# A change to a kernel

A Trainium2 kernel in raw Bass. Each change is traced through the code before it is run; then its result is given, and at the end why.

## The inputs

From the reference program:

~~~python
D_MODEL = 1024
BATCH = 1
SEQ = 256
DEPTH = 2
GRID_W = 64
CTX_LEN = 256
N_HEADS = D_MODEL // 128
HEAD_DIM = 64
V_DIM = 2 * HEAD_DIM
QK_WIDTH = N_HEADS * 2 * HEAD_DIM
V_WIDTH = N_HEADS * V_DIM
F_GROUPS = 4
F_WIDTH = D_MODEL // 2
F_GROUP_DIM = F_WIDTH // F_GROUPS
IN_WIDTH = 2 * QK_WIDTH + V_WIDTH + F_WIDTH
Q_BLOCK = 128
ROPE_THETA = 10000.0
ROPE_AXIS_DIM = HEAD_DIM // 2
ROPE_HALF = ROPE_AXIS_DIM // 2
ATTN_SCALE = HEAD_DIM ** -0.5
N_EXPERTS = 16
N_GROUPS = 4
EXPERTS_PER_GROUP = N_EXPERTS // N_GROUPS
TOP_K = 2
D_EXPERT = D_MODEL // 2
EPS = 1e-6
kernel_name = "hybrid_diffattn_fourier_groupmoe_dit"
_drawn_inputs = setup_inputs
def setup_inputs(seed: int = 0) -> dict:
    key = jax.random.key(seed)
    ks = jax.random.split(key, 24)
    f32 = jnp.float32
    L, D = DEPTH, D_MODEL
    nrm = lambda k, shape, s: jax.random.normal(k, shape, f32) * s
    return {
        "x": nrm(ks[0], (BATCH, SEQ, D), 1.0),
        "c": nrm(ks[1], (BATCH, D), 1.0),
        "ctx": nrm(ks[2], (BATCH, CTX_LEN, D), 1.0),
        "c_ctx": nrm(ks[3], (D,), 1.0),
        "w_ada": nrm(ks[4], (L, D, 6 * D), 0.5 * D ** -0.5),
        "b_ada": nrm(ks[5], (L, 6 * D), 0.02),
        "g_norm1": 1.0 + nrm(ks[6], (L, D), 0.02),
        "w_in": nrm(ks[7], (L, D, IN_WIDTH), D ** -0.5),
        "lam_qk": nrm(ks[8], (L, 4, HEAD_DIM), 0.1),
        "g_subln": 1.0 + nrm(ks[9], (L, V_DIM), 0.02),
        "w_attn_out": nrm(ks[10], (L, V_WIDTH, D), V_WIDTH ** -0.5),
        "w_four_out": nrm(ks[11], (L, F_WIDTH, D), F_WIDTH ** -0.5),
        "w_gate": nrm(ks[12], (L, D, 2 * D), D ** -0.5),
        "b_gate": nrm(ks[13], (L, 2 * D), 0.02),
        "w_out": nrm(ks[14], (L, D, D), D ** -0.5),
        "g_norm2": 1.0 + nrm(ks[15], (L, D), 0.02),
        "w_router": nrm(ks[16], (D, N_EXPERTS), D ** -0.5),
        "b_router": nrm(ks[17], (N_EXPERTS,), 0.01),
        "w_e_gate": nrm(ks[18], (L, N_EXPERTS, D, D_EXPERT), D ** -0.5),
        "w_e_up": nrm(ks[19], (L, N_EXPERTS, D, D_EXPERT), D ** -0.5),
        "w_e_down": nrm(ks[20], (L, N_EXPERTS, D_EXPERT, D), D_EXPERT ** -0.5),
        "g_final": 1.0 + nrm(ks[21], (D,), 0.02),
    }
def setup_inputs(seed=0):
    import zlib
    import numpy as np
    out = dict(_drawn_inputs(seed))
    spreads = {}
    factors = {'g_norm1': 4.028, 'lam_qk': 3.019, 'g_subln': 3.098, 'b_gate': 4.179, 'g_final': 2.75}
    for name, (base, spread) in spreads.items():
        noise = np.random.default_rng([zlib.crc32(name.encode()), seed]).standard_normal(out[name].shape)
        drawn = base * np.exp(spread * noise) if base else spread * noise
        out[name] = __import__('jax').numpy.asarray(drawn.astype(out[name].dtype))
    for name, factor in factors.items():
        out[name] = (out[name] * factor).astype(out[name].dtype)
    return out
~~~

## The kernel

This version passes the check below. Parts that the changes do not touch are left out, as marked.

~~~python
import math
from contextlib import ExitStack
import numpy as np
import concourse.bass as bass
from concourse import mybir
F32 = mybir.dt.float32
F32R = mybir.dt.float32r
I32 = mybir.dt.int32
U32 = mybir.dt.uint32
ACT = mybir.ActivationFunctionType
ALU = mybir.AluOpType
AX = mybir.AxisListType
P = 128
D = 1024
KT = D // P
T = 512
SEQ = 256
DEPTH = 2
# ... lines 19 to 22 left out
NE = 16
# ... lines 24 to 28 left out
CK = 2
CW = 512
RAW = 8
SPL = 4
AG = 6 * D // CW
# ... lines 34 to 38 left out
WS = 4
BANKS = 7
# ... lines 41 to 46 stand in the diff
V_ROWS = 105
C_ID, C_ONE, C_TRI = 0, 128, 256
# ... lines 49 to 56 left out
def constants():
# ... lines 58 to 64 left out
    axis, half, j = d // 32, (d % 32) // 16, d % 16
# ... lines 66 to 80 left out
    for k in range(4):
        t[:, C_TOK + 2 * k:C_TOK + 2 * k + 2] = (k * P + p - FAR)[:, None]
    t[:, C_ROW] = p
    t[:, C_SLOT] = p % HC
    t[:, C_ROW2] = 2 * (p % HC) + p // HC
# ... lines 86 to 88 left out
            + [("V", 0), ("V", 1), ("GA", 0), ("GA", 1), ("WA", 0), ("WA", 1), ("WO", 0), ("WO", 1)])
def stream_of(layer):
# ... lines 91 to 99 stand in the diff
def build(nc, x, c, ctx_tok, c_ctx, w_ada, b_ada, g_norm1, w_in, lam_qk, g_subln, w_attn_out,
          w_four_out, w_gate, b_gate, w_out, g_norm2, w_router, b_router, w_e_gate, w_e_up,
# ... lines 102 to 110 left out
    def view(name, shape, dt, offset):
        return nc.alloc_sbuf_tensor_at(name, shape, dt, offset=offset)
    KB = 1024
# ... lines 114 to 118 left out
    rX, rH, rQ, rV, rG = place(16 * KB), place(32 * KB), place(32 * KB), place(16 * KB), place(32 * KB)
    X = view("x_feat", [P, KT, T], F32, rX)
# ... lines 121 to 125 left out
    O = view("o_tok", [P, 4, HEADS, P], F32, rH)
# ... lines 127 to 145 left out
    ytile = view("ytile", [P, 2, D], F32, rQ + 16 * KB)
    zrow = view("zrow", [P, D], F32, rQ + 28 * KB)
    ring16 = view("ring16", [P, 16, CK, CW], F32, o_raw)
    ring8 = view("ring8", [P, RING - 16, CK, CW], F32, rH)
    xT1 = view("xT1", [P, 2, KT, P], F32, rQ + 8 * KB)
    sg1 = view("sg1", [P, 2, DE // 2], F32, rQ + 16 * KB)
    he1 = view("he1", [P, 2, DE // 2], F32, rQ + 18 * KB)
    heT1 = view("heT1", [P, 2, 2, P], F32, rQ + 20 * KB)
    ytile1 = view("ytile1", [P, 2, CW], F32, rQ + 22 * KB)
# ... lines 155 to 160 stand in the diff
    ot32 = view("ot32", [P, 2, T], F32, rV)
    sg = view("sg", [P, DE], F32, rV)
# ... lines 163 to 168 left out
    Y = view("dft_y", [P, 2, FG, 2, 2 * P], F32, rG + 16 * KB)
    rt = view("rope_t", [P, 2, SEQ], F32, rG + 16 * KB)
# ... lines 171 to 177 stand in the diff
    fhT = view("fhT", [P, KE, P], F32, rH + 6 * KB)
    y2 = view("y2", [P, 4, D], F32, rG + 16 * KB)
# ... lines 180 to 182 left out
    def small(name, shape, dt=F32):
        return view(name, shape, dt, place(int(np.prod(shape[1:])) * 4))
    vrow = view("vrow", [P, P], F32, rV)
    vrow1 = view("vrow1", [P, P], F32, rV + KB)
    vec = [small(f"vec{i}", [P, V_ROWS]) for i in range(DEPTH)]
    mod = [small(f"mod{i}", [P, 48, 2]) for i in range(DEPTH)]
# ... lines 189 to 210 left out
    zss = small("zss", [P, 3, 2])
# ... lines 212 to 227 left out
    ta = passing("ta", [P, 4, NE])
    tb = passing("tb", [P, 4, NE])
    tm = passing("tm", [P, 4])
    oh1 = passing("oh1", [P, 4, NE])
    oh2 = passing("oh2", [P, 4, NE])
    asg = passing("asg", [P, 5, NE])
    w12 = passing("w12", [P, 2, 4])
    wsum = passing("wsum", [P, 4])
    gates = small("gates", [P, 2, 4])
# ... lines 237 to 239 left out
    mrank = view("mrank", [P, 4, NE], F32, rV + 12 * KB)
    start_f = passing("start_f", [P, NE])
# ... lines 242 to 247 stand in the diff
    row_of = small("row_of", [P, NE], U32)
    most_f = passing("most_f", [P, 1])
    past = passing("past", [P, NE])
    most = small("most", [P, 1], I32)
    ps = es.enter_context(nc.psum_tensor("ps", [P, 8, 512], F32))
    ROWS = 2 * T + 4 * P
    xkeep = nc.dram_tensor("xkeep", (P, KT * T), F32).ap()
    hbuf = nc.dram_tensor("hbuf", (T, D), F32).ap()
    hsort = nc.dram_tensor("hsort", (ROWS, D), F32).ap()
    ybuf = nc.dram_tensor("ybuf", (ROWS, D), F32).ap()
    yhalf = nc.dram_tensor("yhalf", (2 * ROWS, CW), F32).ap()
    yrows = [ybuf, yhalf.rearrange("(r q) n -> r (q n)", q=2)]
    def sem(name):
        return es.enter_context(nc.semaphore(name))
# ... lines 262 to 267 left out
    filled, pad_out = sem("filled"), sem("pad_out")
# ... lines 269 to 278 left out
    n_std, aff_ready, ids_done, ids_out = sem("n_std"), sem("aff_ready"), sem("ids_done"), sem("ids_out")
    lam_in, lam_s, lam_e = sem("lam_in"), sem("lam_s"), sem("lam_e")
    a_s, a_neg, a_exp, a_comb, a_tr, a_trc, a_pv, a_oc = (
        sem(f"a_{k}") for k in ("s", "neg", "exp", "comb", "tr", "trc", "pv", "oc"))
    o_ss, o_std, o_nrm, ot_h, ot_l, m_f, m_h, m_l = per_layer(
        "o_ss", "o_std", "o_nrm", "ot_h", "ot_l", "m_f", "m_h", "m_l")
    rt_asg, rt_loc, h_out, y_free, f_sort = per_layer("rt_asg", "rt_loc", "h_out", "y_free", "f_sort")
    e_out = [[sem(f"e_out_{i}_{j}") for j in range(2)] for i in range(DEPTH)]
    picked = sem("picked")
    e_in = [sem("e_in_a"), sem("e_in_b")]
    r_in = raw_in + [sem(f"r_in{k}") for k in range(RAW, RING)]
    r_used, l_t, l_c = sem("r_used"), sem("l_t"), sem("l_c")
    e_xt, e_xh, e_xl, e_sig, e_he, e_ht, e_hh, e_hl, e_ya, e_yd = (
        sem(f"e_{k}") for k in ("xt", "xh", "xl", "sig", "he", "ht", "hh", "hl", "ya", "yd"))
    u_in, u_t, u_xa, u_xb, u_sg, u_he, u_ht, u_hc, u_y = e_in, e_xt, e_xh, e_xl, e_sig, e_he, e_ht, e_hl, e_ya
# ... lines 294 to 301 stand in the diff
    tiles = [[0, 1, 2, 3], [2, 3]]
    items = [[(h, q) for h in range(HEADS) for q in tiles[i]] for i in range(DEPTH)]
    first_item = [0, len(items[0])]
    keys = lambda q: SEQ if q < 2 else T
    def w_chunk(w, k0, n0):
        return w[k0 * P:(k0 + CK) * P, n0:n0 + CW].rearrange("(k p) n -> p k n", p=P)
# ... lines 308 to 324 left out
    r_done = lambda kind, e: r_place[(kind, e, 3)] + 1
# ... lines 326 to 345 left out
    add_tile(("vec", 0), "dve")
# ... lines 347 to 350 left out
            add_tile(("vec", 1), "dve")
# ... lines 352 to 410 left out
        before = exp0[0] // WS if slot(n) < WS else 0
        v = 16 * (before + (n - exp0[0]) // RAW + 1)
        return v if it is None else v + it * (16 * (per // RAW))
    def load(sp, n, src, it=None, per=0):
# ... lines 415 to 421 left out
        for ch in range(4):
# ... lines 423 to 436 left out
    def split_hi(act, n, it=None, per=0):
# ... lines 438 to 440 left out
        act.activation(whi(n), raw[:, slot(n), :, :], ACT.Copy).then_inc(hi_ready, 1)
    def split_lo(dve, n, it=None, per=0):
        dve.wait_ge(hi_ready, scaled(n + 1, it, per))
        dve.tensor_tensor(wlo(n), raw[:, slot(n), :, :], whi(n).bitcast(F32), ALU.subtract).then_inc(lo_ready, 1)
    def product(pe, acc, sh, sl, mh, ml, first, last):
# ... lines 446 to 451 stand in the diff
        return ps[:, b0:b0 + nb, 0:4 * cap].rearrange("p b (k t) -> p b k t", k=4)
    def spread(ap, shape):
        return ap.to_broadcast(shape)
    def load_vectors(eng, i):
        rows = [(V_C, c[0], 8), (V_C + 8, c_ctx, 8), (V_BADA, b_ada[i], 48), (V_G1, g_norm1[i], 8),
                (V_G2, g_norm2[i], 8), (V_BG, b_gate[i], 16), (V_SUB, g_subln[i], 1), (V_GF, g_final, 8)]
        for r, src, k in rows:
            eng.dma_start((vrow, vrow1)[i][r:r + k, :], src.rearrange("(k p) -> k p", p=P)).then_inc(vec_in[i], 16)
    block = es.enter_context(nc.Block())
    @block.sync
    def _(sp):
        sp.dma_start(cst[:, 0:C_TRI], consts[:, 0:C_TRI]).then_inc(cst_in, 16)
        for s_, src in enumerate((ctx_tok, x)):
            sp.dma_start(tok0[:, 2 * s_:2 * s_ + 2, :], src[0].rearrange("(t p) n -> p t n", p=P)).then_inc(tok_in, 16)
        load_vectors(sp, 0)
        first4 = stream_of(0)[:WS]
        for n, (s, ch) in enumerate(first4):
            load(sp, n, chunk_of(0, s, ch))
        sp.dma_start(cst[:, C_TRI:], consts[:, C_TRI:]).then_inc(cst2_in, 16)
        for i in range(DEPTH):
# ... lines 472 to 476 left out
            def weights(n, w, e, it=None):
                for ch in range(4):
                    if w is w_e_down:
                        src = w[i, e, ch * P:(ch + 1) * P, :].rearrange("p (h n) -> p h n", h=2)
                    else:
                        src = w[i, e, CK * ch * P:CK * (ch + 1) * P, :].rearrange("(p k) n -> p k n", k=CK)
# ... lines 483 to 494 left out
            else:
                for n, (kind, e, ch) in enumerate(r_stream):
# ... lines 497 to 504 left out
                    if kind == "d":
                        src = w_e_down[i, e, ch * P:(ch + 1) * P, :].rearrange("p (h n) -> p h n", h=2)
                    else:
                        src = (w_e_gate if kind == "g" else w_e_up)[i, e, CK * ch * P:CK * (ch + 1) * P, :].rearrange(
# ... lines 509 to 512 left out
            nt = len(tiles[i])
# ... lines 514 to 537 left out
        sp.wait_ge(out_done, 32)
    @block.gpsimd
    def _(pool):
        pool.memset(cond[:, :, :], 0.0).then_inc(filled, 1)
        pool.memset(epst[:, :], EPS).then_inc(filled, 1)
        pool.memset(zrow[:, :], 0.0).then_inc(filled, 1)
        for b in range(5):
            load_ada(pool, b)
            if b == 0:
                load_vectors(pool, 1)
                pool.dma_start(lamv[:, :, :], lam_qk.rearrange("(a l) m d -> a (l m) d", a=1)
                               .to_broadcast([P, 4 * DEPTH, HD])).then_inc(lam_in, 16)
                pool.dma_start(wr[:, :, :], w_router.rearrange("(k p) n -> p k n", p=P)).then_inc(small_in, 16)
                pool.dma_start(brb[:, :], b_router.rearrange("(a n) -> a n", a=1).to_broadcast([P, NE])).then_inc(small_in, 16)
        pool.wait_ge(filled, 3)
        pool.wait_ge(n_lo, KT)
        for r in range(T // P, ROWS // P):
            pool.dma_start(hsort[r * P:(r + 1) * P, :], zrow[:, :]).then_inc(pad_out, 16)
        for i in range(DEPTH):
            if i == 0:
                for b in range(5, AG):
                    load_ada(pool, b)
            wait_all_emptied(pool, (i, "n1"))
            pool.wait_ge(roped[i], 1)
            pool.dma_start(xkeep, X[:, :, :].rearrange("p k t -> p (k t)")).then_inc(x_kept[i], 16)
# ... lines 563 to 567 left out
            pool.dma_start(X[:, :, :].rearrange("p k t -> p (k t)"), xkeep).then_inc(x_back[i], 16)
            cap = CAP[i]
            if i == 0:
                pool.sem_inc(y_free[i], 2)
                def fetch(e):
                    if e >= 2:
                        pool.wait_ge(e_xt, NE * i + e - 1)
                    pool.indirect_dma_start(xg[0:cap, e % 2, :], None, hbuf,
                                            bass.IndirectOffsetOnAxis(ap=ids[0:cap, e:e + 1], axis=0),
                                            bounds_check=T - 1, oob_is_err=False).then_inc(e_in[e % 2], 16)
                def store(e):
# ... lines 579 to 583 left out
                    pool.indirect_dma_start(ybuf, bass.IndirectOffsetOnAxis(ap=row_of[0:cap, e:e + 1], axis=0),
                                            ytile[0:cap, e % 2, :], None,
                                            bounds_check=ROWS - 1, oob_is_err=False).then_inc(e_out[i][e % 2], 16)
# ... lines 587 to 598 left out
            else:
                def fetch(p):
                    if p >= 2:
                        pool.wait_ge(u_t, NE + p - 1)
                    pool.indirect_dma_start(xg[:, p % 2, :], None, hbuf, bass.IndirectOffsetOnAxis(ap=ids[:, p:p + 1], axis=0),
                                            bounds_check=T - 1, oob_is_err=False).then_inc(u_in[p % 2], 16)
                def store(e):
                    pool.wait_ge(u_y, NE + e + 1)
                    pool.indirect_dma_start(yhalf, bass.IndirectOffsetOnAxis(ap=row_of[:, e:e + 1], axis=0),
                                            ytile1[:, e % 2, :], None,
                                            bounds_check=2 * ROWS - 1, oob_is_err=False).then_inc(e_out[i][e % 2], 16)
                pool.wait_ge(h_out[i], 16 * len(tiles[i]))
                wait_emptied(pool, (i, "ids", 0))
                fetch(0)
                fetch(1)
# ... lines 614 to 625 stand in the diff
                    pool.wait_ge(pad_out, 16 * (ROWS // P - T // P))
                for t in tiles[i]:
                    pool.dma_start(y1[:, t, :], hbuf[t * P:(t + 1) * P, :]).then_inc(f_sort[i], 16)
                pool.wait_ge(f_sort[i], 16 * len(tiles[i]))
                for s in range(2):
                    for t in tiles[i]:
                        pool.indirect_dma_start(hsort, bass.IndirectOffsetOnAxis(ap=loc[:, s, t:t + 1], axis=0),
                                                y1[:, t, :], None).then_inc(f_sort[i], 16)
# ... lines 634 to 643 stand in the diff
            take_tile(pe, ("vec", i))
            pe.wait_ge(vec_in[i], 16 * 8)
            pe.transpose(bank(("vec", i))[:, 0:V_ROWS], src[0:V_ROWS, :], ident[0:V_ROWS, 0:V_ROWS]).then_inc(tile_done, 1)
        pe.wait_ge(cst_in, 16)
        pe.wait_ge(tok_in, 32)
        for k in range(KT):
            take_tile(pe, ("x0", k))
            for t in range(4):
                m = pe.transpose(bank(("x0", k))[:, t * P:(t + 1) * P], tok0[:, t, k * P:(k + 1) * P], ident)
            m.then_inc(tile_done, 1)
        turn_vectors(0, vrow)
        def ada_chunk(b, ch):
            layer, g = ADA_GROUPS[b]
            part = ada_part_of(b)
# ... lines 658 to 808 left out
        for i in range(DEPTH):
# ... lines 810 to 960 left out
            def turn_hidden1(e):
                pe.wait_ge(u_he, NE + e + 1)
                if e:
                    pe.wait_ge(u_hc, NE + e)
                for c_ in range(2):
                    m = pe.transpose(ps[:, 2, c_ * P:(c_ + 1) * P], he1[:, e % 2, c_ * P:(c_ + 1) * P], ident)
                m.then_inc(u_ht, 1)
            def down1(e):
                pe.wait_ge(u_hc, NE + e + 1)
                if e >= 2:
                    pe.wait_ge(u_y, NE + e - 1)
                for ch in range(4):
                    n = r_place[("d", e, ch)]
                    pe.wait_ge(r_in[n % RING], r_base(n) + 16 * (n // RING + 1))
                    for q in range(2):
                        m = pe.matmul(ps[HC * q:HC * (q + 1), 3 + e % 2, :],
                                      heT1[:, e % 2, ch % 2, HC * (ch // 2):HC * (ch // 2 + 1)], r_slot(n)[:, q, :],
                                      start=ch == 0, stop=ch == 3, skip_group_check=True)
                    m.then_inc(r_used, 1)
# ... lines 980 to 990 stand in the diff
                    into_hidden(nb + 8 * e, e, 0)
                    later_ids(1 + 2 * e)
# ... lines 993 to 1012 left out
            else:
# ... lines 1014 to 1034 stand in the diff
                    for k in range(KT):
                        m = pe.transpose(ps[:, 4 + k // 4, (k % 4) * P:(k % 4 + 1) * P], xg[:, 0, k * P:(k + 1) * P], ident)
                    m.then_inc(f_pe[i], 1)
                    pe.wait_ge(f_dve[i], r * 5 + 1)
# ... lines 1039 to 1043 left out
                    pe.wait_ge(f_dve[i], r * 5 + 3)
# ... lines 1045 to 1047 left out
                    pe.wait_ge(f_dve[i], r * 5 + 4)
# ... lines 1049 to 1066 left out
    def _(act):
# ... lines 1068 to 1084 left out
        def norm_apply(name, c0, scale, bias, split):
            o, os = KT * norms[name], KT * (norms[name] // 2)
            for k in range(KT):
# ... lines 1088 to 1091 left out
                dst = hf[:, k % 2] if split else h2T[:, k]
# ... lines 1093 to 1099 left out
        def empty_ada(part):
            act.wait_ge(ada_used, 4 * ADA_PARTS[part])
            act.activation(ada_row[part][:, :], ps[:, 7, 0:AC], ACT.Copy).then_inc(ada_rows, 1)
        def empty_step(i, s):
# ... lines 1104 to 1106 left out
            for t in range(4):
                key = (i, kind, s[1], t)
                b = 4 * s[1] + t
                if kind == "WA":
                    act.wait_ge(m_f[i], b + 1)
                    act.activation(Hhi[:, b, c0:T], G[:, b, c0:T], ACT.Copy).then_inc(m_h[i], 1)
                    continue
                wait_tile(act, key)
                if kind == "F":
                    m = act.activation(FT[:, t, c0:T], bank(key)[:, c0:T], ACT.Copy)
                elif kind == "QK":
                    cc = 0 if s[1] >= 2 else c0
                    if i == 0 and b == 0:
                        act.wait_ge(pad_out, 16 * (ROWS // P - T // P))
                    m = act.activation(QK[:, b, cc:T], bank(key)[:, cc:T], ACT.Copy)
                elif kind == "V":
                    m = act.activation(V[:, t, s[1] * CW:(s[1] + 1) * CW], bank(key)[:, :], ACT.Copy)
                else:
                    off = V_BG + (0 if kind == "GA" else 8) + b
                    if kind == "GA" and b == 0:
                        act.wait_ge(roped[i], 2 * HEADS)
                    m = act.activation((GA if kind == "GA" else G)[:, b, c0:T], bank(key)[:, c0:T], ACT.Sigmoid,
                                       bias=vec[i][:, off:off + 1])
                m.then_inc(free_act, 1)
        def attention(i):
# ... lines 1132 to 1134 left out
            for j in range(len(its) + 4):
                if j == len(its):
                    warm(ACT.Sqrt)
                if j < len(its):
# ... lines 1139 to 1142 left out
                    for m_ in range(2):
                        act.activation(E[:, b, m_, 0:keys(q)], ps[:, 2 * b + m_, 0:keys(q)], ACT.Exp,
                                       bias=aneg[:, b, m_:m_ + 1], scale=ATT_SCALE,
                                       accum_out=asum[:, b, m_:m_ + 1]).then_inc(a_exp, 1)
# ... lines 1147 to 1166 left out
            for h in range(HEADS):
# ... lines 1168 to 1171 left out
                act.activation(ot32[:, h % 2, col0[i]:T], bank(key)[:, col0[i]:T], ACT.Identity,
                               scale=gsub[:, 0:1]).then_inc(free_act, 1)
# ... lines 1174 to 1192 left out
        for ch in range(4):
# ... lines 1194 to 1199 left out
        for i in range(DEPTH):
# ... lines 1201 to 1228 left out
            t0, key = tiles[i][0], (i, "tk")
# ... lines 1230 to 1258 left out
            def hidden_hi(e):
                act.wait_ge(e_ht, cb + e + 1)
                act.activation(turned(hehi, cap), turned_ps(6, 1, cap), ACT.Copy).then_inc(e_hh, 1)
            def result(n, e, j, it=None):
                act.wait_ge(w_used, scaled(n, it, 24))
                act.wait_ge(y_free[i], e + 1)
                act.activation(ytile[0:cap, j, 0:CW], ps[0:cap, 2, :], ACT.Copy).then_inc(e_ya, 1)
            def tokens_a(p):
                act.wait_ge(u_t, NE + p + 1)
                if p >= 2:
                    act.wait_ge(r_used, r_done("u", 2 * p - 3))
                act.activation(xT1[:, p % 2, 0:4, :].rearrange("p k t -> p (k t)"), ps[:, 5, :], ACT.Copy).then_inc(u_xa, 1)
            def gated1(e):
                act.wait_ge(r_used, r_done("g", e))
# ... lines 1273 to 1283 stand in the diff
                act.wait_ge(h_out[i], 16 * len(tiles[i]))
                tokens_hi(0)
                splits(nb + 4, 4)
                act.wait_ge(rt_loc[i], 1)
# ... lines 1288 to 1310 left out
            else:
                tokens_a(0)
                for e in range(NE):
# ... lines 1314 to 1329 stand in the diff
                    act.wait_ge(f_pe[i], r * 4 + 2)
                    act.activation(fsg[:, :], ps[:, 0, :], ACT.Sigmoid).then_inc(f_act[i], 1)
# ... lines 1332 to 1342 stand in the diff
    def _(dve):
        chain = [0]
        def link(ins):
            chain[0] += 1
            ins.then_inc(dve_chain, 1)
            dve.wait_ge(dve_chain, chain[0])
        def stt(o, a, s, b, op0, op1):
            return dve.scalar_tensor_tensor(out=o, in0=a, scalar=s, in1=b, op0=op0, op1=op1)
# ... lines 1351 to 1366 left out
        def adaln(part, i, g0, g1, done):
# ... lines 1368 to 1371 left out
            for ct in range(2):
                for half in range(2):
                    sums = bank(key)[:, ct * P:(ct + 1) * P].rearrange("p (k h g s) -> p h g s k", k=2, h=2, s=2)
                    ins = dve.tensor_reduce(m.rearrange("p (g c) s -> p g c s", c=4)[:, :, 2 * half + ct, :],
# ... lines 1376 to 1379 left out
            ins = dve.tensor_tensor(m, m, spread(bias, [P, b1 - b0, 2]), ALU.add)
            for sc, blk, g in ((sc1[i], 8, V_G1), (sc2[i], 32, V_G2)):
                if b0 <= blk < b1:
                    link(ins)
                    ins = stt(sc[:, :, :], mod[i][:, blk:blk + 8, :], 1.0,
                              spread(vec[i][:, g:g + 8].unsqueeze(2), [P, KT, 2]), ALU.add, ALU.mult)
            ins.then_inc(done, 1)
        def empty_step(i, s, half=1):
# ... lines 1388 to 1417 left out
            elif kind == "WO":
                if s[1] == 0:
                    dve.wait_ge(small_in, 32)
                    for st in range(2):
                        ins = dve.tensor_tensor(wrs[:, :, st, :], wr[:, :, :], spread(sc2[i][:, :, st:st + 1], [P, KT, NE]), ALU.mult)
# ... lines 1423 to 1494 left out
        def route(i):
# ... lines 1496 to 1511 left out
            for m_, (a_, b_) in enumerate([(0, 1), (0, 2), (0, 3), (1, 2), (1, 3), (2, 3)]):
                ins = dve.tensor_tensor(v(pr)[:, :, :, m_], s4[:, :, :, a_], s4[:, :, :, b_], ALU.add)
# ... lines 1514 to 1534 left out
        def experts_tokens(i):
            t0, nt = tiles[i][0], len(tiles[i])
# ... lines 1537 to 1572 left out
        def places(i):
            t0, nt = tiles[i][0], len(tiles[i])
# ... lines 1575 to 1583 left out
            link(dve.tensor_tensor(v(pos), rank[:, t0:4, :], spread(start_f[:, :].unsqueeze(1), [P, nt, NE]), ALU.add))
            for s, oh in enumerate((oh1, oh2)):
                link(dve.tensor_tensor(v(ta), v(oh), v(pos), ALU.mult))
                link(dve.tensor_reduce(loc_f[:, s, t0:], v(ta), AX.X, ALU.add))
            slot_of = C_ROW if i == 0 else C_SLOT
            link(dve.tensor_scalar(past[:, :], count, cst[:, slot_of:slot_of + 1], 4.0 * FAR, ALU.is_le, ALU.mult))
            if i == 0:
                stt(row_of[:, :], start_f[:, :], cst[:, C_ROW:C_ROW + 1], past[:, :], ALU.add, ALU.add)
# ... lines 1592 to 1597 stand in the diff
        def empty_vectors(i):
            wait_tile(dve, ("vec", i))
            dve.tensor_copy(vec[i][:, :], bank(("vec", i))[:, 0:V_ROWS]).then_inc(free_dve, 1)
        for k in range(0, KT, 2):
            wait_tile(dve, ("x0", k))
            dve.tensor_copy(X[:, k, :], bank(("x0", k))).then_inc(free_dve, 1)
        empty_vectors(0)
        wait_emptied(dve, ("vec", 0))
        dve.wait_ge(cond_sig, 1)
        dve.wait_ge(filled, 3)
        dve.tensor_tensor(cond[:, :, C0:C0 + 2].rearrange("p k s -> p s k"), csig[:, :].rearrange("p (s k) -> p s k", s=2),
                          vec[0][:, V_C:V_C + 16].rearrange("p (s k) -> p s k", s=2), ALU.mult).then_inc(cond_ready, 1)
        norm_inverse("n1_0", 0)
        for ch in range(4):
# ... lines 1612 to 1621 left out
        for i in range(DEPTH):
# ... lines 1623 to 1665 left out
            def result(n, e, j, it=None):
                dve.wait_ge(w_used, scaled(n, it, 24))
                dve.wait_ge(y_free[i], e + 1)
                dve.tensor_copy(ytile[0:cap, j, CW:D], ps[0:cap, 3, :]).then_inc(e_yd, 1)
            def tokens_b(p):
                dve.wait_ge(u_t, NE + p + 1)
                if p >= 2:
                    dve.wait_ge(r_used, r_done("u", 2 * p - 3))
                dve.tensor_copy(xT1[:, p % 2, 4:8, :].rearrange("p k t -> p (k t)"), ps[:, 6, :]).then_inc(u_xb, 1)
            def hidden1(e):
                dve.wait_ge(r_used, r_done("u", e))
# ... lines 1677 to 1679 left out
                dve.tensor_tensor(he1[:, e % 2, :], ps[:, 1, 0:DE // 2], sg1[:, e % 2, :], ALU.mult).then_inc(u_he, 1)
            def hidden_copy(e):
                dve.wait_ge(u_ht, NE + e + 1)
# ... lines 1683 to 1688 stand in the diff
                later_picks(1)
                splits(nb + 6, 2)
# ... lines 1691 to 1719 left out
                result(n + 8, NE - 1, 1)
            else:
# ... lines 1722 to 1733 stand in the diff
                    dve.wait_ge(f_pe[i], r * 4 + 1)
                    dve.tensor_copy(xT32[:, :, :].rearrange("p k t -> p (k t)"),
                                    ps[:, 4:6, :].rearrange("p b n -> p (b n)")).then_inc(f_dve[i], 1)
                    dve.wait_ge(f_act[i], r + 1)
                    dve.tensor_tensor(fgu[:, :], ps[:, 0, :], fsg[:, :], ALU.mult).then_inc(f_dve[i], 1)
                    dve.wait_ge(f_dve[i], r * 5 + 2)
                    dve.tensor_tensor(fhe[:, :], ps[:, 1, :], fgu[:, :], ALU.mult).then_inc(f_dve[i], 1)
                    dve.wait_ge(f_pe[i], r * 4 + 3)
# ... lines 1742 to 1747 stand in the diff
                dve.wait_ge(y_in[t], 32 * (i + 1 if t >= 2 else 1))
                link(dve.tensor_scalar(y1[:, t, :], y1[:, t, :], gates[:, 0, t:t + 1], None, ALU.mult))
                stt(y2[:, t, :], y2[:, t, :], gates[:, 1, t:t + 1], y1[:, t, :], ALU.mult, ALU.add).then_inc(y_sum[i], 1)
            parts = [p for p in streams if p[0] >= col0[i]]
            for k in range(KT):
                key = (i, "yT", k)
                wait_tile(dve, key)
                for a_, b_, cd in parts:
# ... lines 1756 to 1772 stand in the diff
        "w_e_down", "g_final"]
def kernel(**inputs):
# ... lines 1775 to 1788 left out
~~~

## The check

Each version is built for the chip and then run in the instruction-level simulator with its race detector on. The run must end, and the outputs must be finite and agree with the reference within bounds. A version can fail by a data race, a semaphore race, a deadlock, NaN or inf, wrong values, a read of memory that it has not written, or a refusal by the build. The simulator fills memory that was never written with NaN and refuses most reads of bytes that still belong to an earlier tile.

## Change 1, to the kernel above

~~~diff
--- before.py
+++ after.py
@@ -41,6 +41,8 @@
 EXP_CHUNKS = 12
 CAP = (128, 64)
 HC = 64
+HELD = NE - 2
+ROWSTEPS = 10
 RING = 24
 FAR = 1024
 V_BADA, V_G1, V_G2, V_BG, V_SUB, V_GF, V_C = 0, 48, 56, 64, 80, 81, 89
@@ -91,9 +93,10 @@
     return [(s, ch) for s in steps_of(layer) for ch in range(4)]
 def expert_stream():
     order = [("g", 0), ("u", 0)]
-    for e in range(1, NE):
+    for e in range(1, NE - 1):
         order += [("g", e), ("u", e), ("d", e - 1)]
-    return [(k, e, ch) for k, e in order + [("d", NE - 1)] for ch in range(4)]
+    order += [("d", NE - 2), ("g", NE - 1), ("u", NE - 1), ("d", NE - 1)]
+    return [(k, e, ch) for k, e in order for ch in range(4)]
 ADA_GROUPS = [(0, g) for g in range(4)] + [(0, g) for g in range(4, AG)] + [(1, g) for g in range(AG)]
 ADA_PARTS = (4, AG, 2 * AG)
 ADA_AT = {3 * (b - 3): b for b in range(4, AG)}
@@ -155,6 +158,11 @@
     pick = view("pick", [P, 4, NE, P], F32R, rG)
     pick1 = view("pick1", [P, 4, NE, HC], F32R, rG)
     outt = view("outt", [P, 2, D], F32, rG)
+    y2L = view("y2_last", [P, 2, D], F32, rX)
+    y1L = view("y1_last", [P, 2, D], F32, rX + 8 * KB)
+    ga_half = view("ga_half", [P, CW], F32, rQ + 26 * KB)
+    put_back = view("put_back", [P, 2, 2, P], F32, rQ + 28 * KB)
+    weighed = view("weighed", [P, 2, 2, 2, HC], F32, rQ + 30 * KB)
     V = view("v_tok", [P, 4, D], F32, rV)
     FT = view("f_feat", [P, FG, T], F32, rV)
     osq = view("o_sq", [P, 4, P], F32, rH + 16 * KB)
@@ -171,7 +179,7 @@
     tok0 = view("tok0", [P, 4, D], F32, rG)
     y1 = view("y1", [P, 4, D], F32, rG)
     token_major = view("token_major", [P, 4, D], F32, rV)
-    zsq = view("z_sq", [P, 2, D], F32, rQ)
+    zsq = view("z_sq", [P, 2, D], F32, rQ + 8 * KB)
     fsg = view("fsg", [P, DE], F32, rH)
     fgu = view("fgu", [P, DE], F32, rH + 2 * KB)
     fhe = view("fhe", [P, DE], F32, rH + 4 * KB)
@@ -242,6 +250,7 @@
     pos = passing("pos", [P, 4, NE])
     loc_f = passing("loc_f", [P, 2, 4])
     loc = small("loc", [P, 2, 4], U32)
+    loc_held = small("loc_held", [P, 2, 2], U32)
     starts = small("starts", [P, NE], I32)
     tokr = small("tokr", [P, 4, 2], F32R)
     ids = small("ids", [P, NE], U32)
@@ -294,8 +303,8 @@
     f_go, f_in, f_dn, f_out, f_pe, f_act, f_dve = per_layer("f_go", "f_in", "f_dn", "f_out", "f_pe", "f_act", "f_dve")
     y_in = [sem(f"y_in{t}") for t in range(4)]
     y_sum = [sem(f"y_sum_{i}") for i in range(DEPTH)]
-    z_first, z_sum, z_ss, z_std, out_ready, out_done = (
-        sem(k) for k in ("z_first", "z_sum", "z_ss", "z_std", "out_ready", "out_done"))
+    z_first, z_put, z_sum, z_ss, z_std, out_ready, out_done = (
+        sem(k) for k in ("z_first", "z_put", "z_sum", "z_ss", "z_std", "out_ready", "out_done"))
     cs = lambda a, n: cst[:, a:a + n]
     ident, ones, tri = cs(C_ID, P), cs(C_ONE, P), cs(C_TRI, P)
     col0 = [0, SEQ]
@@ -446,6 +455,8 @@
         pe.matmul(acc, sh, mh, start=first, stop=False, skip_group_check=True)
         pe.matmul(acc, sh, ml, start=False, stop=False, skip_group_check=True)
         return pe.matmul(acc, sl, mh, start=False, stop=last, skip_group_check=True)
+    def last_bank(t):
+        return ps[:, 5:7, :] if t == 0 else ps[:, 3:8:4, :]
     def turned(t, cap):
         return t[:, :, :].rearrange("p (b k) t -> p b k t", k=4)[:, :, :, 0:cap]
     def turned_ps(b0, nb, cap):
@@ -614,12 +625,22 @@
                 wait_emptied(pool, (i, "ids", 3))
                 fetch(2)
                 pool.wait_ge(rt_loc[i], 1)
-                for e in range(NE):
+                for e in range(HELD):
+                    if e == HELD - 1:
+                        pool.wait_ge(l_c, ROWSTEPS - 1)
+                        pool.memset(y1L[:, :, :], 0.0).then_inc(filled, 1)
+                        pool.memset(y2L[:, :, :], 0.0).then_inc(filled, 1)
                     store(e)
                     if e % 2 == 0 and e // 2 + 3 < NE // 2:
                         fetch(e // 2 + 3)
                 for j in range(2):
-                    pool.wait_ge(e_out[i][j], 16 * (NE // 2))
+                    pool.wait_ge(e_out[i][j], 16 * (HELD // 2))
+                pool.wait_ge(filled, 5)
+                for t in tiles[i]:
+                    for s, dst in enumerate((y1L, y2L)):
+                        pool.indirect_dma_start(dst[:, t - 2, :], None, yrows[i][0:2 * P * len(tiles[i]), :],
+                                                bass.IndirectOffsetOnAxis(ap=loc_held[:, s, t - 2:t - 1], axis=0),
+                                                bounds_check=2 * P * len(tiles[i]) - 1, oob_is_err=False).then_inc(y_in[t], 16)
             over = pool.value_load(most[0:1, 0:1], min_val=0, max_val=T)
             with pool.If(over > CAP[i]):
                 if i == 0:
@@ -634,10 +655,17 @@
                 pool.wait_ge(f_sort[i], 48 * len(tiles[i]))
                 pool.sem_inc(f_go[i], 1)
                 pool.wait_ge(f_out[i], 16 * NE * len(tiles[i]))
-            for t in tiles[i]:
-                for s, dst in enumerate((y1, y2)):
-                    pool.indirect_dma_start(dst[:, t, :], None, yrows[i][0:2 * P * len(tiles[i]), :],
-                                            bass.IndirectOffsetOnAxis(ap=loc[:, s, t:t + 1], axis=0)).then_inc(y_in[t], 16)
+                if i:
+                    pool.wait_ge(z_first, 2)
+                    for t in tiles[i]:
+                        for s, dst in enumerate((y1L, y2L)):
+                            pool.indirect_dma_start(dst[:, t - 2, :], None, yrows[i][0:2 * P * len(tiles[i]), :],
+                                                    bass.IndirectOffsetOnAxis(ap=loc[:, s, t:t + 1], axis=0)).then_inc(y_in[t], 16)
+            if i == 0:
+                for t in tiles[i]:
+                    for s, dst in enumerate((y1, y2)):
+                        pool.indirect_dma_start(dst[:, t, :], None, yrows[i][0:2 * P * len(tiles[i]), :],
+                                                bass.IndirectOffsetOnAxis(ap=loc[:, s, t:t + 1], axis=0)).then_inc(y_in[t], 16)
     @block.tensor
     def _(pe):
         def turn_vectors(i, src):
@@ -980,11 +1008,34 @@
             def last_rows(k):
                 if k:
                     pe.wait_ge(l_c, k)
-                for f in range(4 * (k % 2), 4 * (k % 2) + 4):
-                    src = (X[:, f, SEQ:SEQ + P], X[:, f, SEQ + P:T], spread(mod[1][:, 40 + f, 0:1], [P, P]),
-                           spread(vec[0][:, V_GF + f:V_GF + f + 1], [P, P]))[k // 2]
-                    m = pe.transpose(ps[:, 7, (f % 4) * P:(f % 4 + 1) * P], src, ident)
+                if k == 0:
+                    for f in range(KT):
+                        h0 = HC * (f // 4)
+                        m = pe.matmul(ps[h0:h0 + HC, 7, (f % 4) * P:(f % 4 + 1) * P], spread(mod[1][:, 40 + f, 0:1], [P, HC]), ident,
+                                      start=True, stop=True, skip_group_check=True)
+                elif k == ROWSTEPS - 1:
+                    pe.wait_ge(rt_loc[i], 1)
+                    for t in range(2):
+                        for j in range(2):
+                            m = pe.transpose(ps[:, 7, (2 * t + j) * P:(2 * t + j + 1) * P],
+                                             weighed[:, t, j, :, :].rearrange("p c s -> p (c s)"), ident)
+                else:
+                    r = k - 1
+                    for f in range(4 * (r % 2), 4 * (r % 2) + 4):
+                        src = (X[:, f, SEQ:SEQ + P], X[:, f, SEQ + P:T], spread(mod[1][:, 40 + f, 0:1], [P, P]),
+                               spread(vec[0][:, V_GF + f:V_GF + f + 1], [P, P]))[r // 2]
+                        m = pe.transpose(ps[:, 7, (f % 4) * P:(f % 4 + 1) * P], src, ident)
                 m.then_inc(l_t, 1)
+            def put(e):
+                pe.wait_ge(u_y, NE + e + 1)
+                pe.wait_ge(l_c, ROWSTEPS)
+                for t in range(2):
+                    for q in range(2):
+                        m = pe.matmul(last_bank(t)[:, q, :], put_back[HC * q:HC * (q + 1), t, e - HELD, :],
+                                      ytile1[HC * q:HC * (q + 1), e % 2, :], start=e == HELD, stop=e == NE - 1,
+                                      skip_group_check=True)
+                    if e == NE - 1:
+                        m.then_inc(z_put, 1)
             if i == 0:
                 for e in range(2):
                     turn_tokens(e, e)
@@ -1014,21 +1065,30 @@
                 turn_pair(0)
                 for e in range(NE):
                     into_hidden1("g", e)
-                    if e:
+                    if e == NE - 1:
+                        put(HELD)
+                    elif e:
                         turn_hidden1(e - 1)
                     into_hidden1("u", e)
                     if e % 2 and e < NE - 1:
                         turn_pair((e + 1) // 2)
-                    if 2 <= e < 2 + KT:
-                        last_rows(e - 2)
-                    if e:
+                    if e == 0:
+                        last_rows(0)
+                    elif 2 <= e < ROWSTEPS + 1:
+                        last_rows(e - 1)
+                    if e == HELD:
+                        turn_hidden1(e)
+                    if 1 <= e <= HELD:
                         down1(e - 1)
+                    if e == HELD:
+                        down1(e)
                 turn_hidden1(NE - 1)
                 down1(NE - 1)
+                put(NE - 1)
             over = pe.value_load(most[0:1, 0:1], min_val=0, max_val=T)
             with pe.If(over > CAP[i]):
                 if i == DEPTH - 1:
-                    pe.wait_ge(l_c, KT)
+                    pe.wait_ge(l_c, ROWSTEPS)
                     pe.wait_ge(u_y, NE + NE)
                 with pe.Fori(0, NE * len(tiles[i])) as r:
                     pe.wait_ge(f_in[i], r * 48 + 48)
@@ -1273,11 +1333,6 @@
                 if e >= 2:
                     act.wait_ge(u_he, NE + e - 1)
                 act.activation(sg1[:, e % 2, :], ps[:, 0, 0:DE // 2], ACT.Silu).then_inc(u_sg, 1)
-            def result1(e):
-                act.wait_ge(r_used, r_done("d", e))
-                if e >= 2:
-                    act.wait_ge(e_out[i][e % 2], 16 * (e // 2))
-                act.activation(ytile1[:, e % 2, :], ps[:, 3 + e % 2, :], ACT.Copy).then_inc(u_y, 1)
             if i == 0:
                 act.wait_ge(w_used, nb)
                 splits(nb, 4)
@@ -1314,16 +1369,17 @@
                     gated1(e)
                     if e % 2 and e < NE - 1:
                         tokens_a((e + 1) // 2)
-                    if 2 <= e < 2 + KT:
-                        k = e - 2
+                    if e == 0 or 2 <= e < ROWSTEPS + 1:
+                        k = e - 1 if e else 0
                         if k == 0:
+                            dst = ga_half[:, :]
                             act.wait_ge(rt_loc[i], 1)
+                        elif k == ROWSTEPS - 1:
+                            dst = put_back[:, :, :, :].rearrange("p t j n -> p (t j n)")
+                        else:
+                            dst = token_major[:, (k - 1) // 2, ((k - 1) % 2) * CW:((k - 1) % 2 + 1) * CW]
                         act.wait_ge(l_t, k + 1)
-                        act.activation(token_major[:, k // 2, (k % 2) * CW:(k % 2 + 1) * CW], ps[:, 7, :],
-                                       ACT.Copy).then_inc(l_c, 1)
-                    if e:
-                        result1(e - 1)
-                result1(NE - 1)
+                        act.activation(dst, ps[:, 7, :], ACT.Copy).then_inc(l_c, 1)
             over = act.value_load(most[0:1, 0:1], min_val=0, max_val=T)
             with act.If(over > CAP[i]):
                 with act.Fori(0, NE * len(tiles[i])) as r:
@@ -1332,11 +1388,8 @@
                     act.wait_ge(f_dve[i], r * 5 + 5)
         warm(ACT.Sqrt)
         for t in range(2):
-            act.wait_ge(y_in[2 + t], 32 * DEPTH)
-            act.activation(y1[:, 2 + t, :], y1[:, 2 + t, :], ACT.Identity, scale=gates[:, 0, 2 + t:3 + t]).then_inc(z_first, 1)
-        for t in range(2):
             act.wait_ge(z_sum, t + 1)
-            act.activation(zsq[:, t, :], y2[:, 2 + t, :], ACT.Square, accum_out=zss[:, 0, t:t + 1]).then_inc(z_ss, 1)
+            act.activation(zsq[:, t, :], y1L[:, t, :], ACT.Square, accum_out=zss[:, 0, t:t + 1]).then_inc(z_ss, 1)
             act.wait_ge(z_ss, t + 1)
             act.activation(zss[:, 1, t:t + 1], zss[:, 0, t:t + 1], ACT.Sqrt, bias=epst[:, 0:1], scale=1.0 / D).then_inc(z_std, 1)
     @block.vector
@@ -1592,6 +1645,16 @@
             else:
                 link(stt(past[:, :], start_f[:, :], 2.0, past[:, :], ALU.mult, ALU.add))
                 dve.tensor_scalar(row_of[:, :], past[:, :], cst[:, C_ROW2:C_ROW2 + 1], None, ALU.add)
+            if i:
+                link(dve.tensor_scalar(w12[:, :, t0:], loc_f[:, :, t0:], start_f[:, HELD:HELD + 1], 4.0 * FAR, ALU.is_ge, ALU.mult))
+                dve.tensor_tensor(loc_held[:, :, :], loc_f[:, :, t0:], w12[:, :, t0:], ALU.add)
+                for s, (oh, part) in enumerate(((oh1, ta), (oh2, tb))):
+                    ins = dve.tensor_tensor(v(part), v(oh), spread(gates[:, s, t0:].unsqueeze(2), [P, nt, NE]), ALU.mult)
+                link(ins)
+                link(dve.tensor_tensor(v(ta), v(ta), v(tb), ALU.add))
+                for t in range(2):
+                    dve.tensor_tensor(weighed[:, t, :, :, :], spread(pick1[:, 2 + t, HELD:, :].bitcast(F32).unsqueeze(2), [P, 2, 2, HC]),
+                                      spread(ta[:, 2 + t, HELD:].unsqueeze(2).unsqueeze(3), [P, 2, 2, HC]), ALU.mult)
             dve.tensor_copy(loc[:, :, t0:], loc_f[:, :, t0:])
             dve.tensor_copy(starts[:, :], start_f[:, :])
             dve.tensor_copy(most[:, :], most_f[:, :]).then_inc(rt_loc[i], 1)
@@ -1683,6 +1746,16 @@
                 if e >= 2:
                     dve.wait_ge(r_used, r_done("d", e - 2))
                 dve.tensor_copy(heT1[:, e % 2, :, :].rearrange("p c t -> p (c t)"), ps[:, 2, 0:2 * P]).then_inc(u_hc, 1)
+            def result1(e):
+                if e == 0:
+                    dve.wait_ge(l_c, 1)
+                dve.wait_ge(r_used, r_done("d", e))
+                if e >= 2:
+                    dve.wait_ge(e_out[i][e % 2], 16 * (e // 2))
+                dve.tensor_tensor(ytile1[:, e % 2, :], ps[:, 3 + e % 2, :], ga_half[:, :], ALU.mult).then_inc(u_y, 1)
+            def gathered(t):
+                link(stt(y1L[:, t, :], y1L[:, t, :], gates[:, 0, 2 + t:3 + t], token_major[:, t, :], ALU.mult, ALU.add))
+                stt(y1L[:, t, :], y2L[:, t, :], gates[:, 1, 2 + t:3 + t], y1L[:, t, :], ALU.mult, ALU.add).then_inc(z_first, 1)
             if i == 0:
                 tokens_lo(0)
                 splits(nb + 4, 2)
@@ -1722,12 +1795,23 @@
                 tokens_b(0)
                 places(i)
                 for e in range(NE):
-                    if e:
+                    if 1 <= e <= HELD:
                         hidden_copy(e - 1)
                     hidden1(e)
                     if e % 2 and e < NE - 1:
                         tokens_b((e + 1) // 2)
+                    if e == HELD:
+                        hidden_copy(e)
+                    if 1 <= e <= HELD:
+                        result1(e - 1)
+                    if e == HELD:
+                        result1(e)
+                        dve.wait_ge(y_in[2], 32 * DEPTH)
+                        gathered(0)
                 hidden_copy(NE - 1)
+                dve.wait_ge(y_in[3], 32 * DEPTH)
+                gathered(1)
+                result1(NE - 1)
             over = dve.value_load(most[0:1, 0:1], min_val=0, max_val=T)
             with dve.If(over > CAP[i]):
                 with dve.Fori(0, NE * len(tiles[i])) as r:
@@ -1742,6 +1826,15 @@
                     dve.tensor_copy(fhT[:, :, :].rearrange("p k t -> p (k t)"), ps[:, 6, :]).then_inc(f_dve[i], 1)
                     dve.wait_ge(f_pe[i], r * 4 + 4)
                     dve.tensor_copy(ytile[:, 0, :], ps[:, 2:4, :].rearrange("p b n -> p (b n)")).then_inc(f_dve[i], 1)
+                if i:
+                    dve.wait_ge(z_put, 2)
+                    for t in range(2):
+                        dve.wait_ge(y_in[2 + t], 32 * DEPTH + 32)
+                        ga_row = token_major[:, 2, :]
+                        dve.tensor_tensor(y1L[:, t, :], y1L[:, t, :], ga_row, ALU.mult)
+                        link(dve.tensor_tensor(y2L[:, t, :], y2L[:, t, :], ga_row, ALU.mult))
+                        gathered(t)
+                        link(dve.memset(last_bank(t), 0.0))
             if i == DEPTH - 1:
                 continue
             for t in tiles[i]:
@@ -1756,17 +1849,15 @@
                     m = stt(X[:, k, a_:b_], bank(key)[:, a_:b_], mod[i][:, 40 + k, cd:cd + 1], X[:, k, a_:b_],
                             ALU.mult, ALU.add)
                 m.then_inc(free_dve, 1)
-        dve.wait_ge(l_c, KT)
+        dve.wait_ge(z_first, 2)
         for t in range(2):
-            z = y2[:, 2 + t, :]
-            dve.wait_ge(z_first, t + 1)
-            link(stt(z, z, gates[:, 1, 2 + t:3 + t], y1[:, 2 + t, :], ALU.mult, ALU.add))
-            link(dve.tensor_tensor(z, z, token_major[:, 2, :], ALU.mult))
-            dve.tensor_tensor(z, z, token_major[:, t, :], ALU.add).then_inc(z_sum, 1)
+            z = y1L[:, t, :].rearrange("p (q n) -> p q n", q=2)
+            dve.wait_ge(z_put, t + 1)
+            dve.tensor_tensor(z, last_bank(t), z, ALU.add).then_inc(z_sum, 1)
         for t in range(2):
             dve.wait_ge(z_std, t + 1)
             link(dve.reciprocal(zss[:, 2, t:t + 1], zss[:, 1, t:t + 1]))
-            stt(outt[:, t, :], y2[:, 2 + t, :], zss[:, 2, t:t + 1], token_major[:, 3, :], ALU.mult, ALU.mult).then_inc(out_ready, 1)
+            stt(outt[:, t, :], y1L[:, t, :], zss[:, 2, t:t + 1], token_major[:, 3, :], ALU.mult, ALU.mult).then_inc(out_ready, 1)
     es.close()
 _INS = ["x", "c", "ctx", "c_ctx", "w_ada", "b_ada", "g_norm1", "w_in", "lam_qk", "g_subln", "w_attn_out",
         "w_four_out", "w_gate", "b_gate", "w_out", "g_norm2", "w_router", "b_router", "w_e_gate", "w_e_up",
~~~

### Trace

1. The diff in order.
- Constants: `HELD = 14`, `ROWSTEPS = 10`.
- `expert_stream` moves ("d",14) ahead of ("g",15).
- New views: `y2L` at rX and `y1L` at rX+8K (8 KiB each). `ga_half` rQ+26K (2 KiB), `put_back` rQ+28K (2 KiB), `weighed` rQ+30K (2 KiB). `zsq` moves from rQ to rQ+8K.
- `loc_held` (16 bytes), semaphore `z_put`, helper `last_bank` (banks 5,6 or 3,7).
- Pool: memsets of y1L and y2L, 14 stores, gathers through `loc_held` with a bounds check, and a second gather in the overflow branch.
- PE: ten `last_rows` steps on bank 7, `put` into `last_bank`, reordered loop.
- ACT: loses `result1`; evacuates ten bank 7 steps; tail squares y1L.
- DVE: `weighed` and `loc_held` in `places`, `result1`, `gathered`, overflow repair, new tail.

2. Space. rQ is 32 KiB: `ytile1` [P,2,512] F32 is 4 KiB at 22K to 26K, then ga_half to 28K, put_back to 30K, weighed to 32K. That is exact. `zrow` is [P,1024] at rQ+28K to 32K, overlapping put_back and weighed. Its readers are the `pad_out` DMAs; ACT waits `pad_out` at layer 0 QK before writing QK, so they are done long before layer 1. rX is 16 KiB: y2L 0 to 8K, y1L 8K to 16K. No collision here.

3. X against y1L/y2L. `last_rows` reads X for r=0..3, k=1..4. Pool waits `pool.wait_ge(l_c, ROWSTEPS - 1)`, i.e. 9: steps 0..8 evacuated, so the X transposes are complete. Other layer 1 readers of X, such as the norm and `xkeep`, come before the experts. `l_c` is incremented only by ACT, in order. The memsets precede gathers by `pool.wait_ge(filled, 5)`: 3 earlier plus 2. Earlier waits on `filled` are for 3, which the first three pool memsets reach; the last two come much later.

4. Does Pool deadlock at e=13? l_c=9 means step k=8, which PE issues at e=9 (`last_rows(e - 1)`, 2<=e<11, k=1..9). PE's e=9 needs tokens and ids, not store 13. Closed. Fetch indices: e=0,2,4,6,8 give 3..7, all below HELD.

5. Ring order. Stream: g0,u0,g1,u1,d0,...,g14,u14,d13,d14,g15,u15,d15. PE at e=14: g14, `turn_hidden1(13)`, u14, `turn_hidden1(14)`, `down1(13)`, `down1(14)`. At e=15: g15, `put(14)`, u15; then `turn_hidden1(15)`, `down1(15)`, `put(15)`. This consumption matches the new stream.

6. Layer 1 PE waits at e=14. `turn_hidden1(14)` needs `u_he` 15 of the layer, and `u_hc` 14 (hidden_copy(13)). DVE at e=14: hidden_copy(13), hidden1(14), hidden_copy(14), result1(13), result1(14). hidden_copy(13) waits u_ht 14, which PE gives before u14. hidden1(14) waits u14 and the Silu. hidden_copy(14) waits `r_done("d", 12)`, which PE did at e=13. Then down1(13), down1(14), result1(13), result1(14). `down1(14)` waits `u_y` NE+13, result1(12), which DVE does at e=13. No cycle.

7. DVE then waits `y_in[2]` at e=14, before hidden1(15). y_in[2] at layer 0 is 32; layer 1 gathers add 32, so 64. `y_in` for t=2,3: `32*DEPTH`=64. The gathers need e_out of stores 0..13, which need u_y NE+14, result1(13), already done. PE meanwhile runs g15 and `put(14)`, which needs u_y NE+15 (result1(14), before the wait) and l_c 10. So progress holds.

8. `put` banks. put(14) writes banks 5,6 and 3,7 with start. Banks 5 and 6 hold token turns: `turn_pair` last for p=7 at e=13; tokens_a(7)/tokens_b(7) read them at e=13. PE's g14 uses xT1, so it waits those copies in left-out lines of `into_hidden1`; u_y NE+15 also follows tokens_b on DVE. ACT's tokens_a precedes gated1(14), which gates hidden1(14), hence result1(14). Bank 7: l_c>=10 covers its last read. Bank 3: expert 14 uses `3 + 14 % 2` = 3, read by result1(14), waited through u_y. Expert 15 uses bank 4. So bank 3 is free.

9. `put` row tiles. For q=0 lhsT and ytile1 are at partitions 0..63, for q=1 at 64..127: different row tiles. Outputs are `last_bank(t)[:, q, :]`: bank 5/6 or 3/7. Is one bank written by two row tiles concurrently? For t=0, q=0 is bank 5 only, q=1 bank 6 only; put(15) repeats the same row tile per bank. Each bank sees one row tile, which the Trainium skill's row-tile rule allows. Start at e=14, accumulation at 15. Between, bank 3 or others are not touched by start matmuls: u15 uses bank 1; turn_hidden1 bank 2; down1(15) bank 4. Closed.

10. `put_back` contents. `weighed[:, t, j, c, s]` is [token, slot duplicate c, s], transposed to [c*64+s, token] at block 2t+j. Both halves thus hold all 64 slots. ytile1 rows: partition 64q+s holds output half q, since down1 puts `HC * q` from column q of the slot; ring q is the output half h. Matches bank q.

11. `ga_half`. k=0 matmul with lhsT = spread(mod column) [128,64], rhs = ident: out[m,n]=mod[n], exact up to fp32. Half h0=64*(f//4) gets features f%4. The rows fit ytile1's halves. `start=True` for f=0..3 on quadrants 0,1 clears bits in the same bank, harmless since no accumulation. The broadcast lhsT has step 0, the form already used by transposes. ACT reads at e=0 after `l_t` 1. Write of ga_half also waits rt_loc. Nonetheless ACT at e=0 waits rt_loc, DVE's places precedes hidden1(0), so no cycle. result1(0) waits l_c 1; later ones inherit it.

12. `last_rows(0)` waits nothing on bank 7: what used it before? Previously step 0 at e=2 likewise had none. PE's `into_hidden1("g",0)` needs fetched ids, i.e. ids emptied, and router reads. The "WO"/"h" row banks precede h_out. `places` may read a rank bank: `mrank` is an SBUF view, and `rank` and `count` are left out. If `count` lay in PSUM bank 7, places' read would race; BANKS=7 puts tiles in 0..6, while bank 7 held ada rows and possibly counts. PE's ids matmuls need pick, which follows count in `experts_tokens`, but `places` reads `count` later. The definition is unprinted, and nothing shown puts it in PSUM.

13. `weighed` reads pick1 at rG, [P,4,16,64] F32R = 16 KiB. Who overwrites rG before places? `outt` at the tail; y1 only in overflow, after rt_loc (unseen waits). Layer 1's ids matmuls only read it. `fetch` into xg: 8 KiB at rQ if xT1 starts at 8K. Fine.
The multiplications by ta on `weighed` follow `link`; `dve_chain` waits cover. loc_held follows a link for w12. `w12` reuse: gates already computed from it in route. The final inc on `most` copy signals rt_loc; PE reads weighed after rt_loc. DVE completes in order (strict FIFO), so the last increment covers the unlinked ones.

14. `weighed` operands. Output weighed[:, t] is [P,2,2,HC]; in0 pick1[:, 2+t, 14:, :] unsqueezed at 2 and spread [P,2,2,64]; in1 [P,2,1,1] spread. Three free dims. Legal in shape. `loc_held` U32 from floats: held slots get index + 4096, past the bound 511, skipped; memset zero stays. In layer 1, start_f of expert 14 separates positions, since starts ascend with e. FAR-style offsets remain finite.

15. Tail. gathered(t) reads token_major[:, 0..1], written by k=1..4, ordered through l_c? DVE saw y_in[2], which follows Pool's l_c>=9. y2L reads similarly. token_major at rV is 16 KiB; `mrank` at rV+12K is token_major[:, 3], written at k=7,8 after rt_loc. `token_major` at k=1 also follows rt_loc. ga is folded in ytile1; gathered adds x rows. Then z = last_bank + y1L after z_put. `gathered(1)`'s own write and the tail read: `z_first>=2`. zsq at rQ+8K to 16K overlaps xT1, whose readers finished before z_put. Previously at rQ (xg); no problem. `outt` at rG overlaps pick1, ids long done.

16. PE's final: DVE `result1(15)` follows gathered(1), which waits y_in[3]; Pool needs nothing from 15. put(15) waits u_y 32. ytile1[15%2=1] rewriting at result1(15) waits `e_out[1]` 16*7 = 112: stores 1,3,...,13 = 7. result1(14) waits 112 on e_out[0]: stores 0..12, 7. Satisfied. The semaphore value per store is shared but each wait equals the full issued total.

17. Overflow branch. yhalf rows rewritten, y_in[2+t] waited to 96, z_first 4. DVE waits z_put 2 before zeroing. Tail wait z_first>=2 is same engine afterwards. In the branch PE matmuls follow `u_y` 32 but may write banks 5 or 3 before z_put consumers; the put result is discarded there. Seeds suit; branch likely untaken.

18. Remaining exposure is `gathered`'s second stt, which reads y1L just written: `link` waits. `e_out` DMA into yhalf read by the gathers is complete through 16*7 waits. Unwritten yhalf rows of experts 14, 15 are never read because bounds skip them. Riskiest access: `put(14)` starting in bank 3, closed by `pe.wait_ge(u_y, NE + e + 1)`. No printed line yields a failure, so a pass is forecast, with bank 7's earlier users the residual doubt.

Verdict before the run: it passes the check (chance of passing: 70 in 100).

### Result

The version deadlocked.

~~~text
DeadlockException: Deadlock detected!
simulate(): machine quiescent with 8 timeline(s) still parked — deadlock:
  Core 0: DVE waits for an instruction of its own.
  The program has branches, so an instruction said to be still to come may never run.
  Core 0: DVE is stuck at I-13133 (TensorScalarPtr, kernel.py:1403): dve_chain (Sem122) is 371 and must be >= 377. DVE I-13135 (Reciprocal, kernel.py:1859) would add 1, but comes 1 instruction after this wait, on the same engine.
  Core 0: PE is stuck at I-13148 (EventSemaphore): barrier_Pool_Activation_PE_DVE_SP_release (Sem97) is 0 and must be >= 1. PL I-13155 (EventSemaphore) would add 4, but comes 1 instruction after I-13154, where PL is stuck.
  Core 0: PL is stuck at I-13154 (EventSemaphore, just after kernel.py:662): barrier_Pool_Activation_PE_DVE_SP_gather (Sem96) is 2 and must be >= 4. SP I-13151 (Drain, just after kernel.py:548) would add 1, but comes 3 instructions after I-1297, where SP is stuck; 1 more instruction would add to it.
  Core 0: ACT is stuck at I-13146 (EventSemaphore, just after kernel.py:1394): barrier_Pool_Activation_PE_DVE_SP_release (Sem97) is 0 and must be >= 1. PL I-13155 (EventSemaphore) would add 4, but comes 1 instruction after I-13154, where PL is stuck.
  Core 0: SP is stuck at I-1297 (DMACopy, kernel.py:548): out_ready (Sem249) is 0 and must be >= 1. DVE I-13133 (TensorScalarPtr, kernel.py:1403) would add 1, but DVE i
~~~

## Trying a fix

The DVE is held at the final `stt`: `dve_chain` is 371 and 377 is wanted, and the next increment, the second `reciprocal`, comes later on the same engine. `link` counts in Python while the code is built. The added `if i:` block under `with dve.If(over > CAP[i])` calls it three times per tile: the `y2L` product, the first `stt` of `gathered`, and the `memset`. Two tiles give 6. The branch is evidently not taken, so the count is 6 ahead: 370 real increments plus the first `reciprocal` give 371, against 370 + 6 + 1 = 377. The other parked engines follow from this one. The branch needs its own semaphore and count; only resetting `chain[0]` would leave later waits too low when the branch runs. `y_sum[1]` has lost its printed increments and serves. No other printed branch calls `link`.

~~~diff
--- before.py
+++ after.py
@@ -1754,6 +1754,6 @@
                     dve.wait_ge(e_out[i][e % 2], 16 * (e // 2))
                 dve.tensor_tensor(ytile1[:, e % 2, :], ps[:, 3 + e % 2, :], ga_half[:, :], ALU.mult).then_inc(u_y, 1)
-            def gathered(t):
-                link(stt(y1L[:, t, :], y1L[:, t, :], gates[:, 0, 2 + t:3 + t], token_major[:, t, :], ALU.mult, ALU.add))
+            def gathered(t, order=link):
+                order(stt(y1L[:, t, :], y1L[:, t, :], gates[:, 0, 2 + t:3 + t], token_major[:, t, :], ALU.mult, ALU.add))
                 stt(y1L[:, t, :], y2L[:, t, :], gates[:, 1, 2 + t:3 + t], y1L[:, t, :], ALU.mult, ALU.add).then_inc(z_first, 1)
             if i == 0:
@@ -1828,4 +1828,9 @@
                     dve.tensor_copy(ytile[:, 0, :], ps[:, 2:4, :].rearrange("p b n -> p (b n)")).then_inc(f_dve[i], 1)
                 if i:
+                    repaired = [0]
+                    def repair_link(ins):
+                        repaired[0] += 1
+                        ins.then_inc(y_sum[i], 1)
+                        dve.wait_ge(y_sum[i], repaired[0])
                     dve.wait_ge(z_put, 2)
                     for t in range(2):
@@ -1833,7 +1838,7 @@
                         ga_row = token_major[:, 2, :]
                         dve.tensor_tensor(y1L[:, t, :], y1L[:, t, :], ga_row, ALU.mult)
-                        link(dve.tensor_tensor(y2L[:, t, :], y2L[:, t, :], ga_row, ALU.mult))
-                        gathered(t)
-                        link(dve.memset(last_bank(t), 0.0))
+                        repair_link(dve.tensor_tensor(y2L[:, t, :], y2L[:, t, :], ga_row, ALU.mult))
+                        gathered(t, repair_link)
+                        repair_link(dve.memset(last_bank(t), 0.0))
             if i == DEPTH - 1:
                 continue
~~~

With the branch's six links off `dve_chain`, the first `reciprocal` should bring 371 and the wait should ask for 371, whether or not the branch runs. `y_sum[1]` is already allocated, so no space or semaphore is added; a wait on it in a left-out layer 1 line would have stalled already. The run had reached the last scaling, so little remains unseen: the `outt` writes, the output DMAs, and the values from `put`. Chance of passing: 87 in 100.

The patched version passed the check.

The run confirms that keeping the six increments off `dve_chain` ends the hang; the patched version was not run on a chip. The fault is cured, with no overlap or part of the change given up. The repair lines themselves went untested, as the branch is skipped. "`y_sum[1]` has lost its printed increments" is false: `if i == DEPTH - 1: continue` already kept it without any. That no left-out line uses it is a guess. The held `stt` is the one for the first tile: the `reciprocal` for the second comes after it, so the second tile's scaling had not been reached.

## Why change 1 failed

`link` counts at build time, `chain[0] += 1`, while its semaphore rises only when the instruction runs. The two agree after a branch only if the path taken runs as many linked instructions as Python counted for the branch. Before the change the printed DVE lines under `dve.If` ordered themselves on `f_dve[i]`, waited for inside that branch, and called no `link`.

The rule comes from the code of `link`, and the message confirms it. A chip would hang too whenever the branch is skipped, since the wait is in the program: the Trainium skill's page on debugging hangs lists unsatisfiable semaphore waits as a cause. Not run on a chip.

The trace in hindsight. Step 17 checked only the taken path: "Seeds suit; branch likely untaken." What a skipped branch leaves behind was the question that decided the case.

The printed code held the answer: `chain[0] += 1` stands beside `ins.then_inc(dve_chain, 1)` and `dve.wait_ge(dve_chain, chain[0])`. The added lines reach `link` under `dve.If`, and the tail calls `link(dve.reciprocal(...))` afterwards. Counting the semaphore with the branch skipped would have shown the hang for any input that skips it. The patched version gives the branch a count of its own, which no printed line after the branch waits for.

Step 18 is right that `link` orders the read of `y1L` in `gathered`. Its claim "No printed line yields a failure" was reached without asking whether a later `link` can reach its count on both paths.

To carry over. When a change adds instructions under a runtime `If`, check whether a helper there advances a build-time count that code after the branch waits for, and count the semaphore with the branch skipped as well as taken.
